# A change to a kernel

A Trainium2 kernel in raw Bass. Each change is traced through the code before it is run; then its result is given, and at the end why.

## The inputs

From the reference program:

~~~python
D_MODEL = 1024
BATCH = 1
SEQ = 1024
DEPTH = 1
DEC_BATCH = 8
DEC_SEQ = 8
PAST_LEN = 1024
PAGE_SIZE = 128
N_META = 16
HEAD_DIM = 64
N_HEADS_A = 8
N_HEADS_B = 8
N_IDX_HEADS = 8
IDX_DIM = 64
TOP_K_MAX = 256
Q_BLOCK = 128
ROPE_THETA = 10000.0
D_FF = 2816
CONV_W = 3
RMS_EPS = 1e-6
WIDTH_A = N_HEADS_A * HEAD_DIM
WIDTH_B = N_HEADS_B * HEAD_DIM
SPLIT_SIZES = (WIDTH_A, WIDTH_A, WIDTH_A, N_IDX_HEADS * IDX_DIM, IDX_DIM, N_IDX_HEADS,
               WIDTH_B, WIDTH_B, WIDTH_B, D_MODEL, D_MODEL)
IN_WIDTH = sum(SPLIT_SIZES)
kernel_name = 'hybrid_dsa_stickbreaking_convffn_step'
_drawn_inputs = setup_inputs
def setup_inputs(seed: int = 0) -> dict:
    key = jax.random.key(seed)
    ks = jax.random.split(key, 24)
    n_pages = PAST_LEN // PAGE_SIZE
    n_phys = (DEC_BATCH * n_pages * 5) // 4
    nrm = lambda k, shape, scale: jax.random.normal(k, shape, jnp.float32) * scale
    page_table = jax.random.permutation(ks[8], n_phys)[:DEC_BATCH * n_pages]
    page_table = page_table.reshape(DEC_BATCH, n_pages).astype(jnp.int32)
    return {
        'x_prompt': nrm(ks[0], (BATCH, SEQ, D_MODEL), 1.0),
        'x_sample': nrm(ks[1], (DEC_BATCH, DEC_SEQ, D_MODEL), 1.0),
        'cache_k_a': nrm(ks[2], (DEPTH, n_phys, PAGE_SIZE, N_HEADS_A, HEAD_DIM), 1.0),
        'cache_v_a': nrm(ks[3], (DEPTH, n_phys, PAGE_SIZE, N_HEADS_A, HEAD_DIM), 1.0),
        'cache_k_idx': nrm(ks[4], (DEPTH, n_phys, PAGE_SIZE, IDX_DIM), 1.0),
        'cache_k_b': nrm(ks[5], (DEPTH, n_phys, PAGE_SIZE, N_HEADS_B, HEAD_DIM), 1.0),
        'cache_v_b': nrm(ks[6], (DEPTH, n_phys, PAGE_SIZE, N_HEADS_B, HEAD_DIM), 1.0),
        'state_conv': nrm(ks[7], (DEPTH, DEC_BATCH, CONV_W - 1, D_FF), 1.0),
        'page_table': page_table,
        'meta_tokens': nrm(ks[9], (N_META, D_MODEL), 1.0),
        'g_attn': 1.0 + nrm(ks[10], (DEPTH, D_MODEL), 0.02),
        'w_in': nrm(ks[11], (DEPTH, D_MODEL, IN_WIDTH), D_MODEL ** -0.5),
        'w_branch_a': nrm(ks[12], (DEPTH, WIDTH_A, D_MODEL), WIDTH_A ** -0.5),
        'w_branch_b': nrm(ks[13], (DEPTH, WIDTH_B, D_MODEL), WIDTH_B ** -0.5),
        'w_o': nrm(ks[14], (DEPTH, D_MODEL, D_MODEL), D_MODEL ** -0.5),
        'g_ffn': 1.0 + nrm(ks[15], (DEPTH, D_MODEL), 0.02),
        'w_up': nrm(ks[16], (DEPTH, D_MODEL, 2 * D_FF), D_MODEL ** -0.5),
        'conv_w': nrm(ks[17], (DEPTH, CONV_W, D_FF), CONV_W ** -0.5),
        'conv_b': nrm(ks[18], (DEPTH, D_FF), 0.02),
        'w_down': nrm(ks[19], (DEPTH, D_FF, D_MODEL), D_FF ** -0.5),
        'g_final': 1.0 + nrm(ks[20], (D_MODEL,), 0.02),
    }
def setup_inputs(seed=0):
    import zlib
    import numpy as np
    out = dict(_drawn_inputs(seed))
    spreads = {}
    factors = {'g_attn': 2.88, 'g_ffn': 2.851, 'conv_b': 5.402, 'g_final': 2.923}
    for name, (base, spread) in spreads.items():
        noise = np.random.default_rng([zlib.crc32(name.encode()), seed]).standard_normal(out[name].shape)
        drawn = base * np.exp(spread * noise) if base else spread * noise
        out[name] = jnp.asarray(drawn.astype(out[name].dtype))
    for name, factor in factors.items():
        out[name] = (out[name] * factor).astype(out[name].dtype)
    return out
~~~

## The kernel

This version passes the check below. Parts that the changes do not touch are left out, as marked.

~~~python
from contextlib import ExitStack, contextmanager
import numpy as np
import concourse.bass as bass
import concourse.mybir as mybir
F32 = mybir.dt.float32
F32R = mybir.dt.float32r
BF16 = mybir.dt.bfloat16
I32 = mybir.dt.int32
ALU = mybir.AluOpType
ACT = mybir.ActivationFunctionType
AX = mybir.AxisListType
P = 128
# ... lines 13 to 16 left out
NP_ROWS = META + SEQ
NB, NQ = 8, 8
# ... lines 19 to 22 left out
HD = 64
PAIRS = HEADS // 2
# ... lines 25 to 29 left out
NT = (NP_ROWS + P - 1) // P
# ... lines 31 to 35 left out
SK = PAST + NQ
# ... lines 37 to 44 left out
    def __init__(self, sem, n=0):
        self.sem, self.n = sem, n
# ... lines 47 to 49 left out
def tile_rows(t):
    return P if t < NT - 1 else TAIL
def key_width(t):
    return min((t + 1) * P, NP_ROWS)
def chunks(width, size=512):
    return [(a, min(size, width - a)) for a in range(0, width, size)]
def norm_transpose(nc, ctx, tag, load_rows, x_all, sums, gamma, ident, hi, lo, packed, prefetch=None):
    def sb(name, shape, dt=F32):
        return ctx.enter_context(nc.sbuf_tensor(f"{tag}_{name}", shape, dt))
    def sem(name):
        return nc.alloc_semaphore(f"{tag}_{name}")
# ... lines 61 to 69 left out
    rows_in = [sem(f"rows_in{t}") for t in range(NT)] if load_rows is not None else None
    gain_in, squared, newton, rooted, normed = (sem("gain_in"), sem("squared"), sem("newton"), sem("rooted"),
                                                sem("normed"))
    turns, hi_out, lo_out = sem("turns"), sem("hi_out"), sem("lo_out")
# ... lines 74 to 161 left out
def projections(nc, ctx, w_in, cos, sin, hi, lo, w_raw, raw_in, proj):
    def sb(name, shape, dt=F32):
        return ctx.enter_context(nc.sbuf_tensor(f"pr_{name}", shape, dt))
    def sem(name):
        return nc.alloc_semaphore(f"pr_{name}")
# ... lines 167 to 201 left out
    with nc.Block() as block:
# ... lines 203 to 248 left out
        def _(dve):
# ... lines 250 to 258 left out
            def rotary(k, v, t, width, turned):
# ... lines 260 to 271 left out
                half = HD // 2
# ... lines 273 to 310 left out
class Steps:
    def __init__(self, sem, per, unit=1):
        self.sem, self.per, self.unit = sem, per, unit
    def credit(self, engine):
        engine.sem_inc(self.sem, self.per * self.unit)
    def at(self, i, n):
        return self.per * self.unit * i + (self.per + n + 1) * self.unit
def wait_apart(engine, *waits):
    values = [steps.at(i, n) for steps, i, n in waits]
    if not isinstance(waits[0][1], int):
        values = [engine.to_reg(v) for v in values]
    engine.wait_ge(waits[0][0].sem, 1)
    for (steps, _, _), value in zip(waits, values):
        engine.wait_ge(steps.sem, value)
def last_user(n, ring, per):
    return n - ring if n >= ring else max(x for x in range(per) if x % ring == n % ring) - per
def sample_index(nc, ctx, proj, cache, pages, sel8, ident, scores_out):
    def sb(name, shape, dt=F32):
        return ctx.enter_context(nc.sbuf_tensor(f"si_{name}", shape, dt))
    def sem(name):
        return nc.alloc_semaphore(f"si_{name}")
    CH = chunks(SK, SK // 3)
    NC = len(CH)
# ... lines 334 to 350 left out
    numbers_in, rows_in, padded = sem("numbers_in"), sem("rows_in"), sem("padded")
# ... lines 352 to 355 left out
    turns = Steps(sem("turns"), 2)
    turned_out = Steps(sem("turned_out"), 2)
    dotted = Steps(sem("dotted"), 2 * NC)
# ... lines 359 to 361 left out
    masked = Steps(sem("masked"), 2)
# ... lines 363 to 511 left out
def prompt_index(nc, ctx, proj, sample_scores, ident, scores):
    def sb(name, shape, dt=F32):
        return ctx.enter_context(nc.sbuf_tensor(f"pi_{name}", shape, dt))
    def sem(name):
        return nc.alloc_semaphore(f"pi_{name}")
    UNITS = [(t, hh) for t in INDEX_TILES for hh in range(2)]
    DOTS = [(2 * k + hh, hh, t, a, n) for k, t in enumerate(INDEX_TILES) for a, n in chunks(key_width(t))
            for hh in range(2)]
    NU, ND, RING, NR = len(UNITS), len(DOTS), 6, 4
# ... lines 521 to 530 left out
    keys_in, weights_in, rows_in = sem("keys_in"), sem("weights_in"), sem("rows_in")
# ... lines 532 to 534 left out
    turns = Steps(sem("turns"), len(GROUPS))
    q_out = Steps(sem("q_out"), len(GROUPS))
    dotted = Steps(sem("dotted"), ND)
# ... lines 538 to 540 left out
    with nc.Block() as block:
        @block.sync
        def _(sp):
# ... lines 544 to 546 left out
            with sp.Fori(0, PAIRS) as i:
                sp.wait_ge(turns.sem, turns.at(i, -1))
                sp.dma_start(q_rows[:], tiled[:, :, bass.ds(O_QI + P * i, P)]).then_inc(rows_in, 16)
# ... lines 550 to 564 left out
        def _(pe):
# ... lines 566 to 574 left out
            with pe.Fori(0, PAIRS) as i:
                pe.wait_ge(rows_in, 16 * i + 16)
                for g, (t0, n) in enumerate(GROUPS):
                    pe.wait_ge(q_out.sem, q_out.at(i, last_user(g, 2, len(GROUPS))))
# ... lines 579 to 581 left out
                for c, (u, hh, t, a, n) in enumerate(DOTS):
                    if hh == 0:
                        pe.wait_ge(q_out.sem, q_out.at(i, t // 4))
                        pe.wait_ge(relued.sem, relued.at(i, last_user(c + 1, RING, ND)))
                    own = slice(hh * HD, (hh + 1) * HD)
                    pe.matmul(dots[c % RING][:, 0:n], q_t[own, t * P:(t + 1) * P], k_t[own, a:a + n],
                              start=True, stop=True).then_inc(dotted.sem, 1)
        @block.scalar
        def _(act):
            for x in (q_out, relued):
                x.credit(act)
            for g, (t0, n) in enumerate(GROUPS):
                act.wait_ge(keys_turned, g + 1)
                act.activation(k_t[:, t0 * P:(t0 + n) * P], dots[g][:, 0:n * P], ACT.Copy).then_inc(keys_out, 1)
            with act.Fori(0, PAIRS) as i:
                act.wait_ge(dotted.sem, dotted.at(i, -1))
# ... lines 598 to 601 left out
                for c, (u, hh, t, a, n) in enumerate(DOTS):
                    act.wait_ge(dotted.sem, dotted.at(i, c))
                    if a == 0:
                        act.wait_ge(added.sem, added.at(i, last_user(u, NR, NU)))
# ... lines 606 to 609 left out
        def _(dve):
            added.credit(dve)
            dve.wait_ge(weights_in, 16)
            dve.tensor_scalar(w_rows[:], w_in_rows[:], HEADS ** -0.5, None, ALU.mult).then_inc(scaled, 1)
# ... lines 614 to 616 left out
            with dve.Fori(0, PAIRS) as i:
                for u, (t, hh) in enumerate(UNITS):
# ... lines 619 to 621 left out
                    dve.scalar_tensor_tensor(scores[0:r, t, 0:w], relu[u % NR][0:r, 0:w],
                                             w_rows[0:r, t, bass.ds(2 * i + hh, 1)], scores[0:r, t, 0:w],
                                             ALU.mult, ALU.add).then_inc(added.sem, 1)
class Bisection:
    BITS, TURNS = 31, PAIRS
# ... lines 627 to 630 left out
        def sb(name, dt=F32):
            return ctx.enter_context(nc.sbuf_tensor(f"bi_{name}", [P, n], dt))
# ... lines 633 to 644 left out
    def begin(self, dve):
# ... lines 646 to 657 left out
        dve.tensor_scalar(self.one[:], self.pos[:], -1.0, 1.0, ALU.mult, ALU.add).then_inc(self.begun, 1)
        dve.wait_ge(self.begun, 4)
    def part(self, dve, i, n, parts):
        steps, tiles = self.steps, len(INDEX_TILES)
        for x in range(n * self.PER * tiles // parts, (n + 1) * self.PER * tiles // parts):
# ... lines 663 to 666 left out
            if j == 0:
# ... lines 668 to 670 left out
                dve.tensor_tensor(self.thr[:], self.cand[:].bitcast(F32), self.sign[:],
                                  ALU.mult).then_inc(steps.sem, 1)
# ... lines 673 to 682 left out
def top_k(nc, ctx, search, masks, sample_mask):
    def sb(name, shape, dt=F32):
        return ctx.enter_context(nc.sbuf_tensor(f"tk_{name}", shape, dt))
    def sem(name):
        return nc.alloc_semaphore(f"tk_{name}")
# ... lines 688 to 704 left out
    def vector(dve):
# ... lines 706 to 719 left out
        dve.tensor_tensor(thr[:], search.cand[:].bitcast(F32), search.sign[:], ALU.mult).then_inc(ended, 1)
# ... lines 721 to 725 left out
        dve.tensor_scalar(need[:], search.count[:], -1.0, float(TOPK), ALU.mult, ALU.add).then_inc(ended, 1)
        n = 4
        for j, t in enumerate(INDEX_TILES):
# ... lines 729 to 735 left out
            dve.scalar_tensor_tensor(rk, rk, need[:, j:j + 1], eq, ALU.is_le, ALU.mult).then_inc(ended, 1)
# ... lines 737 to 739 left out
            dve.tensor_scalar(masks[:, t, 0:w], eq, -1.0, -NEG, ALU.add, ALU.mult).then_inc(ended, 1)
# ... lines 741 to 746 left out
QW = 384
# ... lines 748 to 752 left out
def stick(nc, ctx, proj, ident, search, out_t):
    def sb(name, shape, dt=F32):
        return ctx.enter_context(nc.sbuf_tensor(f"st_{name}", shape, dt))
    def sem(name):
        return nc.alloc_semaphore(f"st_{name}")
    UNITS = []
    for g, (g0, g1) in enumerate(Q_GROUPS):
        top = (g1 - 1) // P
        for kt in range(top, -1, -1):
            q0 = max(kt * P, g0)
            UNITS.append((g, kt, q0, g1 - q0, kt == top, kt == 0, kt * P >= g0))
    NU, NG, R = len(UNITS), len(Q_GROUPS), 3
# ... lines 765 to 770 left out
    v_rows = sb("v_rows", [P, NT, P])
# ... lines 772 to 775 left out
    prob = [sb(f"prob{b}", [P, 2, QW]) for b in range(R)]
# ... lines 777 to 781 left out
    rows_in, v_in = sem("rows_in"), sem("v_in")
    const_made = sem("const_made")
    turns = Steps(sem("turns"), 2)
# ... lines 785 to 793 left out
    powered = Steps(sem("powered"), NU)
    prob_cut = Steps(sem("prob_cut"), len(DIAG))
    used = Steps(sem("used"), NU)
    o_out = Steps(sem("o_out"), NG)
# ... lines 798 to 801 left out
    with nc.Block() as block:
        @block.sync
        def _(sp):
            def load_rows(i):
                sp.dma_start(q_rows[:], tiled[:, :, bass.ds(O_QB + P * i, P)]).then_inc(rows_in, 16)
                sp.dma_start(k_rows[:], tiled[:, :, bass.ds(O_KB + P * i, P)]).then_inc(rows_in, 16)
            def body(i, last):
                sp.wait_ge(used.sem, used.at(i, -1))
                sp.dma_start(v_rows[:], tiled[:, :, bass.ds(O_VB + P * i, P)]).then_inc(v_in, 16)
# ... lines 811 to 813 left out
                for g, (g0, g1) in enumerate(Q_GROUPS):
                    sp.wait_ge(o_out.sem, o_out.at(i, g))
# ... lines 816 to 824 left out
        def _(pool):
# ... lines 826 to 830 left out
            for x in (soft_cut, prob_cut, summed, cleared):
                x.credit(pool)
            def cut(tile, kt):
                r = tile_rows(kt)
# ... lines 835 to 837 left out
            with pool.Fori(0, PAIRS) as i:
                def add_up(m):
                    g, kt, q0, w, first, last, diag = UNITS[m]
                    r, at, end = tile_rows(kt), q0 - Q_GROUPS[g][0], Q_GROUPS[g][1] - Q_GROUPS[g][0]
# ... lines 842 to 857 left out
                for n in range(NU + LAG):
# ... lines 859 to 864 left out
                    if m in diag_no:
                        wait_apart(pool, (powered, i, m))
                        cut(prob[m % R], UNITS[m][1]).then_inc(prob_cut.sem, 1)
        @block.tensor
        def _(pe):
            for x in (turns, scored, completed, used):
                x.credit(pe)
            pe.wait_ge(const_made, 3)
            def score(i, n):
                g, kt, q0, w, first, last, diag = UNITS[n]
                wait_apart(pe, (powered, i, last_user(n, R, NU)))
                for hh in range(2):
                    own = slice(hh * HD, (hh + 1) * HD)
                    ins = pe.matmul(z[n % R][:, hh, 0:w], k_t[own, kt * P:(kt + 1) * P], q_t[own, q0:q0 + w],
                                    start=True, stop=True)
                ins.then_inc(scored.sem, 1)
            def complete(i, n):
                g, kt, q0, w, first, last, diag = UNITS[n]
                r = tile_rows(kt)
# ... lines 884 to 899 left out
            def use(i, n):
                g, kt, q0, w, first, last, diag = UNITS[n]
                r = tile_rows(kt)
                if diag:
                    pe.wait_ge(prob_cut.sem, prob_cut.at(i, diag_no[n]))
                else:
                    pe.wait_ge(powered.sem, powered.at(i, n))
                if first:
                    pe.wait_ge(o_out.sem, o_out.at(i, last_user(g, 2, NG)))
                at = q0 - Q_GROUPS[g][0]
                for hh in range(2):
                    own = slice(hh * HD, (hh + 1) * HD)
                    ins = pe.matmul(o[g % 2][own, at:at + w], v_rows[0:r, kt, own], prob[n % R][0:r, hh, 0:w],
                                    start=first, stop=True, skip_group_check=True)
                ins.then_inc(used.sem, 1)
            with pe.Fori(0, PAIRS) as i:
                pe.wait_ge(rows_in, 32 * i + 32)
                pe.wait_ge(powered.sem, powered.at(i, -1))
                for rows, turn in ((q_rows, 0), (k_rows, 1)):
                    for t in range(NT):
                        bank = z[2 * turn][:, t // 4, :] if t < 8 else z[1][:, turn, :]
                        ins = pe.transpose(bank[:, (t % 4) * P:(t % 4 + 1) * P], rows[:, t, :], ident[:])
# ... lines 922 to 924 left out
                for n in range(NU + USE_LAG):
# ... lines 926 to 929 left out
                    if n == USE_LAG:
                        pe.wait_ge(v_in, 16 * i + 16)
# ... lines 932 to 934 left out
        def _(act):
            for x in (q_out, logged, powered):
                x.credit(act)
            load_exp_ln(nc, act)
            with act.Fori(0, PAIRS) as i:
                act.wait_ge(turns.sem, turns.at(i, 0))
                act.activation(q_t[:, 0:8 * P].rearrange("p (a n) -> p a n", a=2), z[0][:], ACT.Copy,
                               scale=HD ** -0.5)
                act.activation(q_t[:, 8 * P:9 * P], z[1][:, 0, 0:P], ACT.Copy,
                               scale=HD ** -0.5).then_inc(q_out.sem, 1)
                for n in range(NU + LAG):
                    if n < NU:
                        g, kt, q0, w = UNITS[n][:4]
                        r = tile_rows(kt)
                        x = low[n % R][0:r, :, 0:w]
                        act.wait_ge(scored.sem, scored.at(i, n))
                        act.wait_ge(softened.sem, softened.at(i, last_user(n, R, NU)))
# ... lines 952 to 956 left out
                    if n >= LAG:
                        m = n - LAG
                        g, kt, q0, w = UNITS[m][:4]
                        r = tile_rows(kt)
                        act.wait_ge(completed.sem, completed.at(i, m))
                        act.wait_ge(used.sem, used.at(i, last_user(m, R, NU)))
                        act.activation(prob[m % R][0:r, :, 0:w], z[m % R][0:r, :, 0:w],
                                       ACT.Exp).then_inc(powered.sem, 1)
        @block.vector
        def _(dve):
            for x in (k_out, softened, o_out):
                x.credit(dve)
            for b in range(NG):
                stored[b].credit(dve)
            search.begin(dve)
            with dve.Fori(0, PAIRS) as i:
# ... lines 973 to 975 left out
                def evacuate(g):
                    g0, g1 = Q_GROUPS[g]
                    dve.wait_ge(used.sem, used.at(i, LAST[g]))
                    dve.wait_ge(stored[g].sem, stored[g].at(i, -1))
                    dve.tensor_copy(staged[g][:, 0:g1 - g0], o[g % 2][:, 0:g1 - g0]).then_inc(o_out.sem, 1)
                def soften(m):
                    g, kt, q0, w = UNITS[m][:4]
                    r = tile_rows(kt)
                    dve.wait_ge(logged.sem, logged.at(i, 3 * m + 2))
                    before = last_user(m, R, NU)
# ... lines 986 to 990 left out
                for n in range(NU):
                    soften(n)
                    search.part(dve, i, n, NU + 2)
                    if n - 4 in LAST:
                        evacuate(LAST.index(n - 4))
                search.part(dve, i, NU, NU + 2)
                evacuate(NG - 1)
                search.part(dve, i, NU + 1, NU + 2)
def sparse(nc, ctx, proj, ident, masks, masking, out_t):
    def sb(name, shape, dt=F32):
        return ctx.enter_context(nc.sbuf_tensor(f"sp_{name}", shape, dt))
    def sem(name):
        return nc.alloc_semaphore(f"sp_{name}")
    NS, NTB, R = 4, 2, 3
    DOTS = [(t, c, a, w, hh) for t in range(NT) for c, (a, w) in enumerate(chunks(key_width(t))) for hh in range(2)]
    TURNS = [(t, hh, k0, min(4, t + 1 - k0)) for t in range(NT) for hh in range(2) for k0 in range(0, t + 1, 4)]
    dots_of = [[c for c, d in enumerate(DOTS) if d[0] == t] for t in range(NT)]
    turns_of = [[c for c, d in enumerate(TURNS) if d[0] == t] for t in range(NT)]
    assert NT % R == 0
    q_rows, k_rows, v_rows = sb("q_rows", [P, NT, P]), sb("k_rows", [P, NT, P]), sb("v_rows", [P, NT, P])
    q_t, k_t = sb("q_t", [P, ROWS]), sb("k_t", [P, ROWS])
    prob = [[sb(f"prob{b}_{hh}", [P, NP_ROWS]) for hh in range(2)] for b in range(R)]
    prob_t = [[sb(f"prob_t{b}_{hh}", [P, NT, P]) for hh in range(2)] for b in range(2)]
    top = [sb(f"top{b}", [P, 2, 4]) for b in range(R)]
# ... lines 1015 to 1025 stand in the diff
    masked = Steps(sem("masked"), len(DOTS))
# ... lines 1027 to 1033 stand in the diff
    o_out = Steps(sem("o_out"), NT)
    stored = Steps(sem("stored"), 1, 16)
    tiled = proj.rearrange("(t p) n -> p t n", p=P)
    QK = [("q", 0, 4), ("k", 0, 4), ("q", 4, 4), ("k", 4, 4), ("both", 8, 1)]
    def half(hh):
        return slice(hh * HD, (hh + 1) * HD)
    with nc.Block() as block:
        @block.sync
        def _(sp):
            stored.credit(sp)
            def load_rows(i):
                sp.dma_start(q_rows[:], tiled[:, :, bass.ds(O_QA + P * i, P)]).then_inc(rows_in, 16)
                sp.dma_start(k_rows[:], tiled[:, :, bass.ds(O_KA + P * i, P)]).then_inc(rows_in, 16)
            def body(i, last):
                sp.wait_ge(used.sem, used.at(i, -1))
                sp.dma_start(v_rows[:], tiled[:, :, bass.ds(O_VA + P * i, P)]).then_inc(v_in, 16)
                if not last:
                    sp.wait_ge(qk_turned.sem, qk_turned.at(i, 4))
                    load_rows(i + 1)
                sp.wait_ge(o_out.sem, o_out.at(i, NT - 1))
                sp.dma_start(out_t[bass.ds(i, 1), :, 0:NP_ROWS].rearrange("a p n -> p (a n)"),
                             o_all[:, 0:NP_ROWS]).then_inc(stored.sem, 16)
            load_rows(0)
            with sp.Fori(0, PAIRS - 1) as i:
                body(i, False)
            body(PAIRS - 1, True)
            masking[1](sp)
            sp.wait_ge(stored.sem, stored.at(PAIRS - 1, 0))
# ... lines 1062 to 1071 stand in the diff
                    a, w, hh = DOTS[c][2:]
                    if hh == 0:
                        pe.wait_ge(qk_out.sem, qk_out.at(i, 4 if t == 0 else max(2 * (t // 4) + (t < NT - 1), 4 * (a > 0))))
                        pe.wait_ge(masked.sem, masked.at(i, last_user(c + 1, NS, len(DOTS))))
                    pe.matmul(dots[c % NS][:, 0:w], q_t[half(hh), t * P:(t + 1) * P], k_t[half(hh), a:a + w],
                              start=True, stop=True).then_inc(dotted.sem, 1)
            def turn(i, t):
# ... lines 1079 to 1091 stand in the diff
                pe.wait_ge(o_out.sem, o_out.at(i, last_user(t, 2, NT)))
# ... lines 1093 to 1099 stand in the diff
                pe.wait_ge(rows_in, 32 * i + 32)
                pe.wait_ge(masked.sem, masked.at(i, -1))
                pe.wait_ge(turns_out.sem, turns_out.at(i, -1))
                for b, (what, t0, n) in enumerate(QK):
                    for t in range(t0, t0 + n):
                        for k, rows in enumerate([q_rows, k_rows] if what == "both"
                                                 else [q_rows if what == "q" else k_rows]):
                            at = (t - t0 + k) * P
                            ins = pe.transpose(banks[b][:, at:at + P], rows[:, t, :], ident[:])
                    ins.then_inc(qk_turned.sem, 1)
                for n in range(NT + 3):
                    if n < NT:
                        score(i, n)
                    if 2 <= n < NT + 2:
                        turn(i, n - 2)
# ... lines 1115 to 1124 stand in the diff
                for b, (what, t0, n) in enumerate(QK):
                    act.wait_ge(qk_turned.sem, qk_turned.at(i, b))
                    at = slice(t0 * P, (t0 + n) * P)
                    if what in ("q", "both"):
                        ins = act.activation(q_t[:, at], banks[b][:, 0:n * P], ACT.Copy, scale=HD ** -0.5)
                    if what in ("k", "both"):
# ... lines 1131 to 1137 stand in the diff
                        act.wait_ge(lowest.sem, lowest.at(i, t))
                        act.wait_ge(parted.sem, parted.at(i, last_user(t, R, NT)))
                        for hh in range(2):
# ... lines 1141 to 1147 stand in the diff
                        for c in turns_of[t]:
                            hh, k0, m = TURNS[c][1:]
                            w = tile_rows(k0)
# ... lines 1151 to 1159 stand in the diff
                def evacuate(t):
# ... lines 1161 to 1168 stand in the diff
                        r = tile_rows(t)
                        dve.wait_ge(turns.sem, turns.at(i, turns_of[t - R][-1] if t >= R
                                                        else turns_of[t - R][-1] - len(TURNS)))
                        dve.wait_ge(lowest.sem, lowest.at(i, last_user(t, R, NT)))
                        for c in dots_of[t]:
                            k, a, w, hh = DOTS[c][1:]
                            wait_apart(dve, (dotted, i, c))
                            dve.tensor_tensor_reduce(prob[t % R][hh][0:r, a:a + w], dots[c % NS][0:r, 0:w],
                                                     masks[0:r, t, a:a + w], 1.0, LEAST, ALU.add, ALU.max,
                                                     top[t % R][0:r, hh, k:k + 1]).then_inc(masked.sem, 1)
                        dve.wait_ge(masked.sem, masked.at(i, dots_of[t][-1]))
                        dve.wait_ge(powered.sem, powered.at(i, last_user(2 * t + 1, 2 * R, 2 * NT)))
                        dve.tensor_reduce(low[t % R][0:r, :], top[t % R][0:r, :, 0:len(dots_of[t]) // 2], AX.X, ALU.max,
# ... lines 1182 to 1195 stand in the diff
                    evacuate(t)
def sample_attn(nc, ctx, proj, caches, pages, own2, spread, mine, strict, forbid, ident, sample_mask, out_ts,
                next_weights, next_place, next_in):
    def sb(name, shape, dt=F32):
        return ctx.enter_context(nc.sbuf_tensor(f"sa_{name}", shape, dt))
    def sem(name):
        return nc.alloc_semaphore(f"sa_{name}")
    A, B = 0, 1
    COLS = (O_QA, O_KA, O_VA), (O_QB, O_KB, O_VB)
    NU, RING = NB, 3
    HALVES = 2 * NU
    QUAD = P // PAIRS
    IN_HALF = 16 * PAGES
    page_no = sb("page_no", [1, NB * PAGES], I32)
    q_rows = [sb(f"q_rows{b}", [P, NB // 2, HD]) for b in range(2)]
    q_t = [[sb(f"q_t{b}_{s}", [P, NB // 2, PAIRS, QUAD]) for s in range(2)] for b in range(2)]
    masks = sb("masks", [P, NB // 2, SK], BF16)
    new_keys = [sb(f"new_keys{b}", [NB * NQ, WB]) for b in range(2)]
    new_keys_t = [sb(f"new_keys_t{b}", [P, PAIRS, NB * NQ]) for b in range(2)]
    new_values = [sb(f"new_values{b}", [P, WB]) for b in range(2)]
# ... lines 1216 to 1218 left out
    prob = [sb(f"prob{b}", [P, SK]) for b in range(2)]
# ... lines 1220 to 1225 left out
    top, low, total, part = (sb(n, [P, 1]) for n in ("top", "low", "total", "part"))
    all_out = [sb(f"all_out{b}", [P, PAIRS, NB * NQ]) for b in range(2)]
    z = [ctx.enter_context(nc.psum_tensor(f"sa_z{b}", [P, 3, 512], F32)) for b in range(2)]
    turned = [ctx.enter_context(nc.psum_tensor(f"sa_turned{k}", [P, 512], F32)) for k in range(2)]
    numbers_in, rows_in, masks_in, stored = sem("numbers_in"), sem("rows_in"), sem("masks_in"), sem("stored")
# ... lines 1231 to 1233 left out
    turns = [sem(f"turns{k}") for k in range(2)]
    emptied = [sem(f"emptied{k}") for k in range(2)]
    dotted, masked, logged, softened, log_a = (sem("dotted"), sem("masked"), sem("logged"), sem("softened"),
                                               sem("log_a"))
    powered, shared, new_spread, new_turned, new_out = (sem("powered"), sem("shared"), sem("new_spread"),
# ... lines 1239 to 1253 left out
    with nc.Block() as block:
# ... lines 1255 to 1290 left out
        def _(pool):
# ... lines 1292 to 1296 left out
            pool.wait_ge(rows_in, 16 * (2 * 2 * HEADS + 4))
            for b in range(2):
                for i in range(NB // 2):
                    ins = pool.tensor_tensor(q_wide[b][:, i, :, :], q_rows[b][:, i:i + 1, :].to_broadcast([P, 2, HD]),
                                             own2[:, :, None].to_broadcast([P, 2, HD]), ALU.mult)
                ins.then_inc(widened, 1)
            for u in range(NU):
                b = u % 2
                pool.wait_ge(powered, u + 1)
                if u:
                    pool.wait_ge(new_turned, u)
                pool.tensor_tensor(prob_new[:], prob[b][:, None, PAST:SK].to_broadcast([P, NB, NQ]),
                                   mine[:, u // 2, :, None].to_broadcast([P, NB, NQ]), ALU.mult).then_inc(new_spread, 1)
        @block.tensor
        def _(pe):
            def turn(h, j):
# ... lines 1313 to 1316 left out
                for p in range(PAIRS):
                    ins = pe.transpose(turned[g % 2][:, cols(p)], keys[h % RING][:, j, cols(p)], ident[:])
                ins.then_inc(turns[g % 2], 1)
            def score(h, c):
# ... lines 1321 to 1335 left out
                ins.then_inc(dotted, 1)
            def turn_probs(u):
                b = u % 2
                pe.wait_ge(powered, u + 1)
                for k in range(2):
                    g = prob_group(u, k)
                    pe.wait_ge(emptied[k], g // 2)
                    for j in range(4):
                        ins = pe.transpose(turned[k][:, cols(j)], prob[b][:, cols(4 * k + j)], ident[:])
                    ins.then_inc(turns[k], 1)
                pe.wait_ge(new_spread, u + 1)
                pe.transpose(z[b][0:NB * NQ, 2, P:2 * P], prob_new[:].rearrange("p s q -> p (s q)"),
                             ident[:]).then_inc(new_turned, 1)
# ... lines 1349 to 1365 left out
            def sum_heads(u):
                b = u % 2
                pe.wait_ge(own_kept, u + 1)
                pe.matmul(z[b][:, 1, 0:NB * NQ], own[:].rearrange("p a d -> p (a d)"), spread[:], start=True,
                          stop=True).then_inc(summed, 1)
            pe.wait_ge(zeroed, 2)
            for b in range(2):
                pe.wait_ge(widened, b + 1)
                for i in range(NB // 2):
                    ins = pe.transpose(turned[b][:, cols(i)], q_wide[b][:, i, :, :].rearrange("p a d -> p (a d)"), ident[:])
                ins.then_inc(turns[b], 1)
            for b in range(2):
                pe.wait_ge(emptied[b], 1)
                for p in range(PAIRS):
                    ins = pe.transpose(turned[b][:, p * NB * NQ:(p + 1) * NB * NQ], new_keys[b][:, cols(p)],
                                       ident[0:NB * NQ, 0:NB * NQ])
# ... lines 1382 to 1405 left out
        def empty_page(engine, copy, h, j):
            g, c = page_group(h, j), j // 4
            engine.wait_ge(turns[g % 2], g // 2 + 1)
            if j % 4 < 2 and h:
                engine.wait_ge(dotted, 2 * h + c - 1)
# ... lines 1411 to 1422 left out
        def _(act):
            for b in range(2):
                for p in range(PAIRS):
                    for s in range(2):
                        for hh in range(2):
                            at, col = p * QUAD + s * 16 + hh * NQ, COLS[b][0] + (2 * p + hh) * HD
                            act.dma_start(q_rows[b][at:at + NQ, :, :], sample_rows[:, col:col + HD]
                                          .rearrange("(i s q) d -> q i s d", s=2, q=NQ)[:, :, s, :]).then_inc(rows_in, 16)
                act.dma_start(new_keys[b][:], sample_rows[:, COLS[b][1]:COLS[b][1] + WB]).then_inc(rows_in, 16)
                act.dma_start(new_values[b][0:NB * NQ, :], sample_rows[:, COLS[b][2]:COLS[b][2] + WB]).then_inc(rows_in, 16)
# ... lines 1433 to 1451 left out
            def log_b(u, n):
                k = 3 * (u // 2) + n
                if n == 0:
                    act.wait_ge(dotted, 4 * u + 4)
# ... lines 1456 to 1464 left out
            def power(u):
                if u % 2 == A:
                    act.wait_ge(masked, u + 2)
                    act.activation(prob[A][:], prob[A][:], ACT.Exp, bias=low[:], accum_out=total[:]).then_inc(powered, 1)
                else:
                    act.wait_ge(log_a, 2 * (u // 2) + 2)
                    act.activation(prob[B][:], prob[B][:], ACT.Exp).then_inc(powered, 1)
# ... lines 1472 to 1513 left out
        def _(dve):
# ... lines 1515 to 1530 left out
            def mask(u):
                dve.wait_ge(dotted, 4 * u + 4)
                if u >= 2:
                    dve.wait_ge(new_turned, u - 1)
                dve.tensor_tensor_reduce(prob[A][:], flat(A), masks[:, u // 2, :], 1.0, LEAST, ALU.add, ALU.max,
                                         top[:]).then_inc(masked, 1)
                dve.wait_ge(masked, u + 1)
                dve.tensor_scalar(low[:], top[:], -1.0, None, ALU.mult).then_inc(masked, 1)
            def soften(u):
# ... lines 1540 to 1543 left out
                dve.tensor_tensor(soft[:, PAST:SK], soft[:, PAST:SK], strict[:], ALU.mult).then_inc(softened, 1)
# ... lines 1545 to 1549 left out
            def subtract(u):
# ... lines 1551 to 1554 left out
                dve.tensor_tensor(prob[B][:], flat(B), least[:], ALU.subtract).then_inc(log_a, 1)
                dve.wait_ge(log_a, 2 * (u // 2) + 1)
                dve.tensor_tensor(prob[B][:, PAST:SK], prob[B][:, PAST:SK], forbid[:], ALU.add).then_inc(log_a, 1)
            def keep_own(u):
# ... lines 1559 to 1563 left out
                if u % 2 == A:
                    dve.wait_ge(powered, u + 1)
                    dve.reciprocal(part[:], total[:]).then_inc(shared, 1)
                    dve.wait_ge(shared, u // 2 + 1)
                    dve.scalar_tensor_tensor(own[:], of, part[:], mask, ALU.mult, ALU.mult).then_inc(own_kept, 1)
                else:
                    dve.tensor_tensor(own[:], of, mask, ALU.mult).then_inc(own_kept, 1)
# ... lines 1571 to 1598 left out
    def sb(name, shape, dt=F32):
        return ctx.enter_context(nc.sbuf_tensor(f"me_{name}", shape, dt))
    def sem(name):
        return nc.alloc_semaphore(f"me_{name}")
# ... lines 1603 to 1613 left out
    turns, hi_out, lo_out = sem("turns"), sem("hi_out"), sem("lo_out")
# ... lines 1615 to 1729 left out
    def sb(name, shape, dt=F32):
        return ctx.enter_context(nc.sbuf_tensor(f"wo_{name}", shape, dt))
    def sem(name):
        return nc.alloc_semaphore(f"wo_{name}")
# ... lines 1734 to 1788 left out
def ffn(nc, ctx, w_up, w_down, conv_w, conv_b, state, hi, lo, x_all, sums, conv_out):
    def sb(name, shape, dt=F32):
        return ctx.enter_context(nc.sbuf_tensor(f"ff_{name}", shape, dt))
    def sem(name):
        return nc.alloc_semaphore(f"ff_{name}")
    NG, W = 3, PACKED // 3
    assert NG * W == PACKED
    UP_RING, DOWN_RING = 4, 4
    ND = 2 * NT
# ... lines 1798 to 1835 left out
    with nc.Block() as block:
# ... lines 1837 to 1864 left out
        def _(pe):
            def product(k, parity):
                pe.wait_ge(up_lo_made, k + 1)
                for u in range(2 * NG):
                    half, group = u // NG, u % NG
# ... lines 1870 to 1879 left out
            def product_down(k, parity):
                pe.wait_ge(g_lo_made, k + 1)
                pe.wait_ge(down_lo_made, k + 1)
                for v in range(ND):
                    t, half = v // 2, v % 2
# ... lines 1885 to 1948 left out
        def _(dve):
# ... lines 1950 to 1967 left out
            def add_down(k, parity):
                for v in range(ND):
                    t, half = v // 2, v % 2
# ... lines 1971 to 2013 left out
    def sb(name, shape, dt=F32):
        return ctx.enter_context(nc.sbuf_tensor(f"no_{name}", shape, dt))
    def sem(name):
        return nc.alloc_semaphore(f"no_{name}")
# ... lines 2018 to 2129 left out
def kernel(**inputs):
# ... lines 2131 to 2138 left out
    before = np.arange(NQ)[None] < query[:, None]
    place = np.arange(NB * NQ)
    spread = ((pair[:, None] == place[None] // 16) & (odd[:, None] == place[None] // NQ % 2)
# ... lines 2142 to 2181 left out
~~~

## The check

Each version is built for the chip and then run in the instruction-level simulator with its race detector on. The run must end, and the outputs must be finite and agree with the reference within bounds. A version can fail by a data race, a semaphore race, a deadlock, NaN or inf, wrong values, a read of memory that it has not written, or a refusal by the build. The simulator fills memory that was never written with NaN and refuses most reads of bytes that still belong to an earlier tile. The race detector takes semaphore waits and drains, with what follows from them, as order. Queue order serves between TensorE's matmuls and transposes, except in the row-tile case below; on another engine it does not order a compute instruction's write after an earlier compute instruction's read, whatever the distance. It also counts as data races, when nothing orders them, two engines on one PSUM bank and 32-partition quadrant, reads included; two matmuls from different row tiles of one tiling mode into one bank and quadrant; and two Pool instructions in which different Q7 cores both read or both write the same 16 partitions, the cores being counted from each operand's start partition. A wait on an engine's compute instruction covers its earlier compute instructions. Most reads of SBUF or PSUM bytes last written under another tensor's name are refused, padding included.

## Change 1, to the kernel above

~~~diff
--- before.py
+++ after.py
@@ -1015,11 +1015,14 @@
     low = [sb(f"low{b}", [P, 2]) for b in range(R)]
     total = [sb(f"total{b}", [P, 2]) for b in range(R)]
     part = [sb(f"part{b}", [P, 2]) for b in range(R)]
+    shares = [sb(f"shares{b}", [P, 2, P]) for b in range(2)]
+    by_column = [sb(f"by_column{b}", [P, P]) for b in range(2)]
+    ones = sb("ones", [P, HD])
     o_all = sb("o_all", [P, ROWS])
     dots = [ctx.enter_context(nc.psum_tensor(f"sp_dots{b}", [P, 512], F32)) for b in range(NS)]
     turned = [ctx.enter_context(nc.psum_tensor(f"sp_turned{b}", [P, 4, P], F32)) for b in range(NTB)]
-    o = [ctx.enter_context(nc.psum_tensor(f"sp_o{b}", [P, P], F32)) for b in range(2)]
-    rows_in, v_in = sem("rows_in"), sem("v_in")
+    o = [ctx.enter_context(nc.psum_tensor(f"sp_o{b}", [P, 2, P], F32)) for b in range(2)]
+    rows_in, v_in, ones_made = sem("rows_in"), sem("v_in"), sem("ones_made")
     qk_turned = Steps(sem("qk_turned"), 5)
     qk_out = Steps(sem("qk_out"), 5)
     dotted = Steps(sem("dotted"), len(DOTS))
@@ -1027,7 +1030,9 @@
     lowest = Steps(sem("lowest"), NT)
     powered = Steps(sem("powered"), 2 * NT)
     parted = Steps(sem("parted"), NT)
-    shared = Steps(sem("shared"), 2 * NT)
+    shared = Steps(sem("shared"), NT)
+    spread = Steps(sem("spread"), NT)
+    spread_out = Steps(sem("spread_out"), NT)
     turns = Steps(sem("turns"), len(TURNS))
     turns_out = Steps(sem("turns_out"), len(TURNS))
     used = Steps(sem("used"), NT)
@@ -1062,10 +1067,21 @@
         @block.gpsimd
         def _(pool):
             masking[0](pool)
+            pool.memset(ones[:], 1.0).then_inc(ones_made, 1)
+            shared.credit(pool)
+            with pool.Fori(0, PAIRS) as i:
+                for t in range(NT):
+                    r = tile_rows(t)
+                    wait_apart(pool, (parted, i, t), (spread, i, last_user(t, 2, NT)))
+                    for hh in range(2):
+                        ins = pool.tensor_scalar(shares[t % 2][0:r, hh, 0:r], ident[0:r, 0:r], part[t % R][0:r, hh:hh + 1],
+                                                 None, ALU.mult)
+                    ins.then_inc(shared.sem, 1)
         @block.tensor
         def _(pe):
-            for x in (qk_turned, dotted, turns, used):
+            for x in (qk_turned, dotted, turns, spread, used):
                 x.credit(pe)
+            pe.wait_ge(ones_made, 1)
             banks = [x[:] for x in dots] + [turned[0][:].rearrange("p a n -> p (a n)")]
             def score(i, t):
                 for c in dots_of[t]:
@@ -1079,13 +1095,20 @@
                 r = tile_rows(t)
                 for c in turns_of[t]:
                     hh, k0, n = TURNS[c][1:]
-                    wait_apart(pe, (shared, i, 2 * t + hh), (turns_out, i, last_user(c, NTB, len(TURNS))))
+                    wait_apart(pe, (powered, i, 2 * t + hh), (turns_out, i, last_user(c, NTB, len(TURNS))))
                     for j in range(n):
                         kt = k0 + j
                         w = tile_rows(kt)
                         ins = pe.transpose(turned[c % NTB][0:w, j, 0:r], prob[t % R][hh][0:r, kt * P:kt * P + w],
                                            ident[0:r, 0:r])
                     ins.then_inc(turns.sem, 1)
+            def spread_shares(i, t):
+                r = tile_rows(t)
+                wait_apart(pe, (shared, i, t), (o_out, i, last_user(t, 2, NT)))
+                for hh in range(2):
+                    ins = pe.matmul(o[t % 2][half(hh), 1, 0:r], ones[0:r, :], shares[t % 2][0:r, hh, 0:r],
+                                    start=True, stop=True)
+                ins.then_inc(spread.sem, 1)
             def use(i, t):
                 r = tile_rows(t)
                 pe.wait_ge(turns_out.sem, turns_out.at(i, turns_of[t][-1]))
@@ -1093,7 +1116,7 @@
                 for kt in range(t + 1):
                     w = tile_rows(kt)
                     for hh in range(2):
-                        ins = pe.matmul(o[t % 2][half(hh), 0:r], v_rows[0:w, kt, half(hh)],
+                        ins = pe.matmul(o[t % 2][half(hh), 0, 0:r], v_rows[0:w, kt, half(hh)],
                                         prob_t[t % 2][hh][0:w, kt, 0:r], start=kt == 0, stop=kt == t)
                 ins.then_inc(used.sem, 1)
             with pe.Fori(0, PAIRS) as i:
@@ -1115,10 +1138,11 @@
                     if n == 2:
                         pe.wait_ge(v_in, 16 * i + 16)
                     if n >= 3:
+                        spread_shares(i, n - 3)
                         use(i, n - 3)
         @block.scalar
         def _(act):
-            for x in (qk_out, powered, turns_out):
+            for x in (qk_out, powered, turns_out, spread_out):
                 x.credit(act)
             banks = [x[:] for x in dots] + [turned[0][:].rearrange("p a n -> p (a n)")]
             with act.Fori(0, PAIRS) as i:
@@ -1131,7 +1155,7 @@
                         from_k = P if what == "both" else 0
                         ins = act.activation(k_t[:, at], banks[b][:, from_k:from_k + n * P], ACT.Copy)
                     ins.then_inc(qk_out.sem, 1)
-                for n in range(NT + 2):
+                for n in range(NT + 3):
                     if 1 <= n <= NT:
                         t = n - 1
                         r, w = tile_rows(t), key_width(t)
@@ -1141,7 +1165,7 @@
                             x = prob[t % R][hh][0:r, 0:w]
                             act.activation(x, x, ACT.Exp, bias=low[t % R][0:r, hh:hh + 1],
                                            accum_out=total[t % R][0:r, hh:hh + 1]).then_inc(powered.sem, 1)
-                    if n >= 2:
+                    if 2 <= n < NT + 2:
                         t = n - 2
                         r = tile_rows(t)
                         act.wait_ge(used.sem, used.at(i, last_user(t, 2, NT)))
@@ -1151,9 +1175,16 @@
                             act.wait_ge(turns.sem, turns.at(i, c))
                             act.activation(prob_t[t % 2][hh][0:w, k0:k0 + m, 0:r], turned[c % NTB][0:w, 0:m, 0:r],
                                            ACT.Copy).then_inc(turns_out.sem, 1)
+                    if n >= 3:
+                        t = n - 3
+                        r = tile_rows(t)
+                        act.wait_ge(spread.sem, spread.at(i, t))
+                        act.wait_ge(o_out.sem, o_out.at(i, last_user(t, 2, NT)))
+                        act.activation(by_column[t % 2][:, 0:r], o[t % 2][:, 1, 0:r],
+                                       ACT.Copy).then_inc(spread_out.sem, 1)
         @block.vector
         def _(dve):
-            for x in (masked, lowest, parted, shared, o_out):
+            for x in (masked, lowest, parted, o_out):
                 x.credit(dve)
             masking[2](dve)
             with dve.Fori(0, PAIRS) as i:
@@ -1161,8 +1192,10 @@
                     dve.wait_ge(used.sem, used.at(i, t))
                     if t == 0:
                         dve.wait_ge(stored.sem, stored.at(i, -1))
+                    dve.wait_ge(spread_out.sem, spread_out.at(i, t))
                     r = tile_rows(t)
-                    dve.tensor_copy(o_all[:, t * P:t * P + r], o[t % 2][:, 0:r]).then_inc(o_out.sem, 1)
+                    dve.tensor_tensor(o_all[:, t * P:t * P + r], o[t % 2][:, 0, 0:r], by_column[t % 2][:, 0:r],
+                                      ALU.mult).then_inc(o_out.sem, 1)
                 for n in range(NT + 1):
                     if n < NT:
                         t = n
@@ -1182,14 +1215,10 @@
                                           negate=True).then_inc(lowest.sem, 1)
                     if n >= 1:
                         t = n - 1
-                        r, w = tile_rows(t), key_width(t)
+                        r = tile_rows(t)
                         dve.wait_ge(powered.sem, powered.at(i, 2 * t + 1))
-                        dve.wait_ge(shared.sem, shared.at(i, last_user(2 * t + 1, 2 * R, 2 * NT)))
+                        dve.wait_ge(shared.sem, shared.at(i, last_user(t, R, NT)))
                         dve.reciprocal(part[t % R][0:r, :], total[t % R][0:r, :]).then_inc(parted.sem, 1)
-                        dve.wait_ge(parted.sem, parted.at(i, t))
-                        for hh in range(2):
-                            x = prob[t % R][hh][0:r, 0:w]
-                            dve.tensor_scalar(x, x, part[t % R][0:r, hh:hh + 1], None, ALU.mult).then_inc(shared.sem, 1)
                     if n >= 4:
                         evacuate(n - 4)
                 for t in range(NT + 1 - 4, NT):
~~~

### Trace

1. The diff, hunk by hunk.
 - Declarations: `shares` (2 x [P,2,P]), `by_column` (2 x [P,P]) and `ones` [P,HD] are new in SBUF. `o` grows from [P,P] to [P,2,P] in PSUM. `ones_made` is a new semaphore.
 - Steps: `shared` goes from 2*NT to NT per trip. `spread` and `spread_out`, NT each, are new.
 - Pool: a memset of `ones`, a credit of `shared`, and a loop that writes `shares`.
 - PE: credits `spread`, waits `ones_made`, and `turn` waits `powered` instead of `shared`. `spread_shares` writes plane 1 of `o`, and `use` writes plane 0.
 - ACT: the loop runs to NT+3, and a copy of plane 1 into `by_column` is added.
 - DVE: `evacuate` multiplies plane 0 by `by_column`. The scaling of `prob` is removed, along with its `parted` wait.

2. Sizes. NP_ROWS = 16 + 1024 = 1040, so NT = 9 and the last tile has 16 rows. Added SBUF per partition is 2048 + 1024 + 256 = 3328 bytes. That is small, and the total cannot be formed from printed lines. In PSUM, `dots` takes four 2 KiB banks and `turned` takes two. Each `o` is 2*128*4 = 1024 bytes, so it fits in one bank. Eight banks suffice even when each tensor is given its own.

3. Does the normalisation stay correct? Pool forms ident[q,q]*part[q,hh], a diagonal matrix of shares. The matmul with stationary `ones[0:r,:]` (K=r, M=64) and moving `shares` (r x r) gives, at every output row and column q, the sum over q' of shares[q',q] = part[q]. Plane 0 holds head-dim rows by query columns, unnormalised. The product divides each column by its own total, and the 64-row halves match `half(hh)`. The algebra holds.

4. Is each operand legal? Pool reads `ident` and `part` and writes `shares`, all in SBUF. The [r,1] scalar is a normal pointer scalar. ACT reads PSUM and writes SBUF. The DVE `tensor_tensor` has one PSUM input (`o`) and one SBUF input (`by_column`), within the limit of one PSUM tensor input. Matmul outputs are fp32, in one bank, at start partitions 0 and 64. Nothing is refused here. For t=8, `shares[0][0:16,hh,0:16]` and `ones[0:16,:]` agree, and the read of `by_column[0][:,0:16]` stays within what ACT wrote.

5. First writers. `ones` is written by the Pool memset, and PE waits `ones_made` 1. `shares[t%2]` is written before `shared` t, which PE waits. `by_column` is written before `spread_out` t, which DVE waits. `part` is written before `parted` t, which Pool waits. No unwritten byte is read.

6. Ring reuse around `part`, `total` and `shares`. DVE's reciprocal for t=3 rewrites part[0] and waits `shared` at last_user(3,3,9)=0, the instruction that ended Pool's reading. ACT's Exp for t=3 rewrites total[0] and waits `parted` 0, the reader of total. Pool for t=2 rewrites shares[0] and waits `spread` at 0, after the matmuls that read it. For t=0 in a later trip, last_user(0,2,9) = 8-9 = -1, which names tile 8 of the previous trip, in the same slot 0. For t=1 it is 7-9 = -2, tile 7, slot 1. These are correct.

7. `prob` without the scaling. PE's transposes read `prob[t%R][hh]` after `powered` 2t+hh, the Exp that wrote it. DVE's next write into that slot waits for the last turn of t-3. Does the removed `parted` wait leave a reader uncovered? Its only beneficiary was the removed scaling; Pool has its own wait. This place is sound.

8. Deadlock. Take t=2. PE at n=5 needs `shared` 2, hence `parted` 2 (DVE n=3), and `o_out` 0 (DVE n=4). evacuate(0) needs `used` 0 and `spread_out` 0. ACT does `spread_out` 0 at n=3, after Exp 2, the turns of tile 1 and `spread` 0. PE supplies these at n=3 or earlier. DVE n=4 needs the scores of tile 4, which PE issues at n=4. ACT at n=5 waits `o_out` 0, which is also DVE n=4. No cycle appears. At the end, ACT n=11 handles t=8 with `spread` 8 from PE n=11, and DVE then evacuates it.

9. Accumulation bits in the `o` bank. spread(t) uses start=True, clearing the bits of bank and quadrant before use(t) begins. use(t) starts at kt=0 in each half and accumulates afterwards. The two halves lie in quadrants 0-1 and 2-3. No start=True of plane 1 falls between kt=0 and kt=t of that tile, and the next spread in that bank is t+2. The sums are intact, and data in plane 1 stays after the bits clear.

10. Which engines touch the `o` bank at one time? Planes 0 and 1 of `o[t%2]` share one 2 KiB bank: plane 0 is bytes 0-511 of the tensor, plane 1 bytes 512-1023. PE issues `spread_shares(i, n - 3)` and then immediately `use(i, n - 3)`. For t=0, after `.then_inc(spread.sem, 1)`, use(0) waits only `turns_out` 0 and `o_out` at tile 7 of the previous trip, then writes plane 0 of o[0], partitions 0-127. ACT meanwhile waits `spread.at(i, t)` and `o_out` at the same earlier tile, then reads `o[t % 2][:, 1, 0:r]` over all 128 partitions.

11. Does anything order those two? For ACT's read to follow use(0), ACT would need `used` 0. Its `used` wait at n=3 is last_user(1,2,9) = 7-9 = -2, the previous trip. Its turns waits at n=3 cover turn(1), which PE issues before spread(0) at its own n=3. For PE's use(0) to follow ACT's read, PE would need `spread_out` 0, but no PE line waits on `spread_out`. `turns_out` 0 is incremented at ACT n=2, before the copy at n=3. Neither direction is closed.

12. A middle trip, t=4, n=7. ACT holds `used` at 3 from the turns of tile 5, plus `spread` 4 and `o_out` 2. PE's use(4) holds `turns_out` of tile 4 and `o_out` 2, then issues five kt steps of two matmuls. Again ACT reads bank o[0] while these writes are unordered with it. At t=8, n=11, use(8) runs nine steps with the same gap. DVE is safe, because evacuate waits both `used` t and `spread_out` t.

13. Would the disjoint bytes excuse it? The Trainium skill's PSUM page says that a TensorE write and a ScalarE read on one bank and quadrant collide even at disjoint columns, and that guarding must be by bank and quadrant. The check counts the same pair as a data race. All four quadrants overlap.

14. Weighing. Values, bits, rings and progress close. The unordered pair of ACT's copy of plane 1 and PE's `use` writes to plane 0 occurs on every tile, starting with t=0 of the first trip, and does not depend on unseen lines. The forecast is a data race in the form of a PSUM bank conflict.

Verdict before the run: it fails with a data race (chance of passing: 4 in 100).

### Result

The version failed with a data race.

~~~text
PsumBankConflict: PSUM bank conflict (core 0): Activation READ(sp_o0) and the earlier PE WRITE(sp_o0) both use PSUM bank 6, partitions 0-31, and nothing orders them: the earlier instruction is PE instruction #3600 and engine Activation is only synchronized with PE instructions through #3599.
Prior Instruction I-7016 :  PE Matmult wait:S[sp_o_out]>=R[PE_tmp_7007] out=[dt.float32@sp_o0_set:[[256, 64], [1, 128]]] in=[dt.float32@sp_prob_t0_0_set:[[1152, 128], [1, 128]], dt.float32@sp_v_rows_set:[[1152, 128], [1, 64]]] start_tensor_calc=True stop_tensor_calc=True tile_size=(128, 64) tile_position=(0, 0) 
Current Instruction I-7552 : ACT Activation wait:S[sp_o_out]>=R[Activation_tmp_7522] out=[dt.float32@sp_by_column0_set:[[128, 128], [1, 128]]] in=[dt.float32@sp_o0_set+128:[[256, 128], [1, 128]], 0, 1, 0] func=ActivationFunctionType.Copy  update:S[sp_spread_out]++1
~~~

## Trying a fix

Steps 10 and 11 found this. PE instruction #3600 is the first plane 0 matmul of `use` for tile 0; ACT, synchronized through #3599, reads plane 1 of `sp_o0` in bank 6. `use` must wait `spread_out` t, which guards the whole bank.

~~~diff
--- before.py
+++ after.py
@@ -1114,4 +1114,5 @@
                 pe.wait_ge(turns_out.sem, turns_out.at(i, turns_of[t][-1]))
                 pe.wait_ge(o_out.sem, o_out.at(i, last_user(t, 2, NT)))
+                pe.wait_ge(spread_out.sem, spread_out.at(i, t))
                 for kt in range(t + 1):
                     w = tile_rows(kt)
~~~

Every plane 0 write of a tile now follows ACT's read of plane 1, and the next `spread_shares` in that bank already waits `o_out`. The new risk is a deadlock: ACT at n = t + 3 needs from PE `spread` t and, up to t = 7, turns of tile t + 1 and `used` t - 1, all issued by PE before `use` t, so likely no cycle forms. What remains is a second fault that the first one hid, on Pool or in a left-out line. Chance of passing: 88 in 100.

The patched version passed the check.

The pass confirms that ordering ACT's copy ahead of `use` removes the race without a deadlock in the simulator; the patched version was not run on a chip. The patch cures the fault and keeps ACT's copy and the shares. It gives up the overlap of that copy with the same tile's `use`. The try's "must" is too strict: a wait for `used` t before ACT's copy would order the pair in the other direction; that version was not run.

## Why change 1 failed

Two engines on one PSUM bank and quadrant need an order even at disjoint columns; that is the check's rule, and the Trainium skill's PSUM page states it too. Before the change DVE alone read `o`: `evacuate` waited for `used`, and PE's next `use` in that slot waited for `o_out`.

A chip is exposed as well: that page measured PSUM_COLLISION even at disjoint columns, and colliding reads that mostly got wrong data.

The trace in hindsight. The forecast was right. Steps 10 and 11 decided it, by asking for a wait in each direction and finding none.

Step 10 is false in "`o_out` at tile 7 of the previous trip": last_user(0, 2, 9) = 8 - 9 = -1, which is tile 8, as step 6 had it. Step 9 is false in "the next spread in that bank is t+2" for the last two tiles: after t = 7 comes t = 1 of the next trip, after t = 8 comes t = 0, both behind `o_out`. Neither touches the finding.

Step 2 left the SBUF total unformed because lines are left out; the simulator ran, so the build had room. The patched version keeps the diagonal of shares, the ones matmul and both planes, so its pass supports steps 3 and 9.

To carry over. When a change puts a second plane in a PSUM tensor and another engine reads or writes it, check whether both planes share a bank and a 32-partition quadrant and whether that access is ordered against the TensorE writes to the other plane, in one direction or the other, not just after its own plane's producer.
